# A change to a kernel

A Trainium2 kernel in raw Bass. Each change is traced through the code before it is run; then its result is given, and at the end why.

## The inputs

From the reference program:

~~~python
D_MODEL = 1024
BATCH = 1
SEQ = 512
DEPTH = 1
HEAD_DIM = 64
ATTN_GROUPS = ((128, 1), (512, 4), (2048, 16))
ATTN_HEADS_PER_GROUP = 4
ATTN_HEADS = ATTN_HEADS_PER_GROUP * len(ATTN_GROUPS)
ATTN_WIDTH = ATTN_HEADS * HEAD_DIM
ATTN_OUT_WIDTH = ATTN_HEADS_PER_GROUP * HEAD_DIM
ATTN_BLOCK = 128
ROPE_THETA = 500000.0
ROPE_DIM = HEAD_DIM // 4
RWKV_HEADS = D_MODEL // HEAD_DIM
RWKV_WIDTH = RWKV_HEADS * HEAD_DIM
DECAY_LORA = 64
ICLR_LORA = 64
GATE_LORA = 128
D_FF = 4 * D_MODEL
NORM_EPS = 1e-6
GN_EPS = 64e-5
NEG_INF = -1e30
SPLITS = (ATTN_WIDTH, ATTN_WIDTH, ATTN_WIDTH,
          RWKV_WIDTH, RWKV_WIDTH, RWKV_WIDTH,
          DECAY_LORA, ICLR_LORA, GATE_LORA,
          D_MODEL, D_MODEL)
ATTN_QKV_WIDTH = 3 * ATTN_WIDTH
SHIFT_WIDTH = 3 * RWKV_WIDTH + DECAY_LORA + ICLR_LORA + GATE_LORA
IN_WIDTH = sum(SPLITS)
DEPTH_2 = 2
PLE_DIM = 256
Q_BLOCK = 128
EPS = 1e-6
MLA_HEADS = 8
MLA_Q_RANK = 256
MLA_KV_RANK = 128
MLA_NOPE = 64
MLA_ROPE = 32
def setup_inputs(seed=0):
    out = dict(first_inputs(seed))
    for name, value in second_inputs(seed + 1).items():
        if name != "x":
            out[name + "_2"] = value
    return out
def setup_inputs(seed=0):
    import zlib
    import numpy as np
    out = dict(_drawn_inputs(seed))
    spreads = {}
    factors = {'norm_ffn_pre': 3.283,
     'iclr_a0': 5.085,
     'gn_w': 3.936,
     'gn_b': 5.45,
     'g_q_lora_2': 8.0,
     'g_kv_lora_2': 6.906,
     'g_mla_q_2': 8.0,
     'g_mla_k_2': 8.0,
     'g_diff_q_2': 4.142,
     'g_diff_k_2': 4.327,
     'lam_q1_2': 3.19,
     'lam_q2_2': 8.0,
     'lam_k2_2': 4.911,
     'g_win_q_2': 8.0,
     'g_win_k_2': 8.0,
     'conv_b_2': 4.649,
     'g_ple_in_2': 5.987}
    for name, (base, spread) in spreads.items():
        noise = np.random.default_rng([zlib.crc32(name.encode()), seed]).standard_normal(out[name].shape)
        drawn = base * np.exp(spread * noise) if base else spread * noise
        out[name] = jnp.asarray(drawn.astype(out[name].dtype))
    for name, factor in factors.items():
        out[name] = (out[name] * factor).astype(out[name].dtype)
    return out
~~~

## The kernel

This version passes the check below. Parts that the changes do not touch are left out, as marked.

~~~python
from contextlib import ExitStack
import numpy as np
import concourse.bass as bass
from concourse import mybir
F32 = mybir.dt.float32
F32R = mybir.dt.float32r
I32 = mybir.dt.int32
ALU = mybir.AluOpType
ACT = mybir.ActivationFunctionType
AX = mybir.AxisListType.X
P = 128
T = 512
NQ = T // P
D = 1024
KD = D // P
TILES = 8
# ... lines 17 to 20 left out
AH, HD = 12, 64
# ... lines 22 to 54 left out
def tile_of(name, layer, row, col, rows=P, cols=P, at_row=0, at_col=0):
    return (name, layer, row, rows, col, cols, at_row, at_col)
def weight_plan():
# ... lines 58 to 61 left out
    def four(tag, tiles, k=KD, row=0):
        assert len(tiles) == 4
        for t in range(k):
            for name, layer, col in tiles:
                plan.append((tag, [tile_of(name, layer, row + t * P, col)]))
# ... lines 67 to 86 left out
        for part in KRV:
# ... lines 88 to 123 left out
        for half in range(2):
# ... lines 125 to 187 left out
    at, n = {}, 0
    for name, cols in [("c", 8), ("ada_b", 48), ("norm_mix_pre", 8), ("norm_mix_post", 8), ("norm_ffn_pre", 8),
                       ("norm_ffn_post", 8), ("shift_mu", 26), ("decay_w0", 8), ("iclr_a0", 8), ("k_k", 8),
                       ("k_a", 8), ("r_k", 8), ("gn_w", 8), ("gn_b", 8)]:
        at[name] = n
        n += cols
    for name, cols in [("g_mix_2", 8), ("g_q_lora_2", 2), ("g_kv_lora_2", 1), ("g_mla_q_2", 1), ("g_mla_k_2", 1),
                       ("g_diff_q_2", 1), ("g_diff_k_2", 1), ("lam_q1_2", 1), ("lam_k1_2", 1), ("lam_q2_2", 1),
                       ("lam_k2_2", 1), ("g_diff_out_2", 1), ("g_win_q_2", 1), ("g_win_k_2", 1), ("win_sink_2", 8),
                       ("g_ffn_2", 8), ("conv_w_2", 66), ("conv_b_2", 22), ("g_ple_2", 8), ("g_ple_in_2", 8)]:
# ... lines 198 to 201 left out
C_IDENT, C_ONES, C_PAIR, C_MASK4, C_LOW1, C_LOW1T, C_EYE, C_LEVEL = 0, 128, 256, 384, 896, 960, 1024, 1088
# ... lines 203 to 209 left out
def constants():
    c = np.zeros((P, C_END), np.float32)
    i = np.arange(P)
    row, col = i[:, None], i[None, :]
# ... lines 214 to 251 left out
    for at, d in ((M_MOD4, 4), (M_MOD16, 16)):
# ... lines 253 to 256 left out
class Signals:
    def __init__(self, nc, ctx):
        self.nc, self.ctx, self.of = nc, ctx, {}
    def __getitem__(self, name):
        if name not in self.of:
            self.of[name] = self.ctx.enter_context(self.nc.semaphore(name))
        return self.of[name]
class Counts:
    def __init__(self, eng, sem, step):
        self.eng, self.sem, self.last = eng, sem, step
# ... lines 267 to 271 left out
    def up(self, name):
        self.raised[name] = self.raised.get(name, 0) + 1
        self.last = name
        return 1
    def own(self):
        return self.value(self.last, self.raised[self.last])
    def due(self, name, n=1):
        self.seen[name] = self.seen.get(name, 0) + n
        return self.value(name, self.seen[name])
# ... lines 281 to 303 left out
class Buffers:
    def __init__(self, nc, ctx, ncols, cols):
        def sb(name, shape, dt=F32):
            return ctx.enter_context(nc.sbuf_tensor(name, shape, dt))
        self.cols = cols
# ... lines 309 to 312 left out
        self.h_hi, self.h_lo = sb("h_hi", [P, KD, T], F32R), sb("h_lo", [P, KD, T], F32R)
        with nc.sbuf_tensor("plain", [P, 2 * KD + 8, T], F32) as plain:
# ... lines 315 to 318 left out
        self.const = sb("const", [P, C_END])
# ... lines 320 to 326 left out
        self.psum = {"a": ctx.enter_context(nc.psum_tensor("psum_a", [P, BANKS, T], F32)),
                     "d": ctx.enter_context(nc.psum_tensor("psum_d", [P, BANKS, T], F32))}
        c = self.const
        self.ident, self.ones = c[:, C_IDENT:C_IDENT + P], c[:, C_ONES:C_ONES + P]
# ... lines 331 to 333 left out
        ar, art = self.ar, self.art
# ... lines 335 to 342 left out
        self.A_C, self.A_SN, self.A_T = ar(38), ar(39), art(40, 4)
        self.ADA = ar(43)
        self.ADA_RAW = [ar(4 * i, 4) for i in range(KD - ADA_RING)]
        self.ADA_RAW += [self.plain[:, 4 * i:4 * i + 4].rearrange("p n t -> p (n t)") for i in range(ADA_RING)]
        self.N0 = Norm(self, 18)
        self.R_U = ar(0, width=2 * 513).rearrange("p (s n) -> p s n", s=2)
        self.R_PB = self.arena[:, 1028:1028 + 4 * 129].rearrange("p (c n) -> p c n", c=NQ)
        (self.R_R, self.R_K, self.R_V, self.R_T, self.R_SW, self.R_AA, self.R_CUM, self.R_KK) = (
            ar(4 + n) for n in range(8))
        spare = self.plain[:, 0:6].rearrange("p n t -> p (n t)")
        self.R_AR = [t.rearrange("p (c a t) -> p c a t", c=NQ, a=2) for t in (spare[:, 0:2 * T], ar(12, 2))]
        self.R_BH, self.R_KP, self.R_KH = (ar(14 + n) for n in range(3))
        self.R_BV, self.R_G = (ar(17), ar(43), self.plain[:, 4]), (ar(40), ar(44), self.plain[:, 5])
# ... lines 356 to 363 stand in the diff
        self.R_O = self.plain[:, KD:2 * KD]
        self.G_SG = [ar(n) for n in (0, 1, 2, 3, 8, 9, 10, 11)]
        self.G_M = art(30, 8)
        self.Y8, self.N1 = art(12, 8), Norm(self, 20)
        self.F_R, self.F_T = art(0, 4), ar(29)
        self.L_M, self.L_Q, self.L_K = art(0, 8), art(8, 4), art(12, 4)
        self.L_V, self.L_O = (ar(a, 4).rearrange("p (q n) -> p q n", q=NQ) for a in (16, 20))
        self.L_C, self.L_S, self.L_E, self.L_P = art(8, 3), art(24, 2), art(26, 4), art(30, 2)
        self.L_X, self.L_OT = art(24, 8), art(20, 4)
        self.L_PT = [[(slots(ar(4 * m + 2 * i, 2)),) for i in range(2)] for m in range(2)]
        self.L_GATE = [self.plain[:, at + n] for at in (0, KD) for n in range(BW // P, KD)]
        self.L_BIAS, self.L_E6 = self.plain[:, 2 * KD:2 * KD + 2], self.plain[:, 2 * KD + 2:]
        self.L_KRQ, self.L_ROWS = self.plain[:, 2 * KD + 3], (art(2, 2), self.L_E6[:, 0:2])
# ... lines 377 to 387 left out
    def ar(self, at, n=1, width=None):
        w = width if width is not None else n * T
        return self.arena[:, at * T:at * T + w]
# ... lines 391 to 393 left out
        at = (self.cols[name] if l is None else self.cols[name, l]) + k
        return self.par[:, at:at + 1]
    def pcs(self, name, n, l=None):
        at = self.cols[name] if l is None else self.cols[name, l]
# ... lines 398 to 405 left out
        self.ring, self.n, self.ps, self.full, self.free = ring, n, ps, full, free
class Pe(Counts):
    def __init__(self, eng, sem, b, plan):
        super().__init__(eng, sem, "pe_step")
        self.b, self.plan, self.at, self.old_block = b, plan, 0, False
# ... lines 411 to 413 left out
    def tile(self, ring):
        n = self.opened[ring]
        self.opened[ring] += 1
        return Tile(ring, n, self.b.psum[ring][:, n % BANKS], self.sem["full_" + ring], self.sem["free_" + ring])
    def emptied(self, tile):
        return self.value("full_" + tile.ring, tile.n + 1)
    def taken(self, tile):
        return self.value("full_" + tile.ring, tile.n + 1 + BANKS)
# ... lines 422 to 430 left out
        self.at = t + n
# ... lines 432 to 439 left out
def pe_product(pe, dst, tag, hi, lo, k, ready, part=None):
# ... lines 441 to 449 left out
        pe.eng.matmul(dst, wh, lo(t), start=False, stop=False)
        m = pe.eng.matmul(dst, wl, hi(t), start=False, stop=t == k - 1)
    return m
def pe_features(pe, ring, tag, act, k=KD, ready=None):
    tl = pe.tile(ring)
    pe.eng.wait_ge(tl.free, pe.emptied(tl))
    pe_product(pe, tl.ps, tag, *act, k, ready).then_inc(tl.full, pe.up("full_" + ring))
    return tl
def pe_four(pe, ring, tag, act, ready, k=KD):
    tiles = [pe.tile(ring) for _ in range(4)]
    pe.eng.wait_ge(tiles[-1].free, pe.emptied(tiles[-1]))
    for t in range(k):
        pe.eng.wait_ge(pe.sem[ready], pe.due(ready))
        for tl in tiles:
# ... lines 464 to 474 left out
def pe_tokens(pe, ring, tag, n, act, k=KD, between=None):
    tiles = [pe.tile(ring) for _ in range(NQ)]
# ... lines 477 to 495 left out
    tl = pe.tile(ring)
# ... lines 497 to 501 left out
    tl = pe.tile("a")
# ... lines 503 to 507 left out
    tl = pe.tile("d")
# ... lines 509 to 517 left out
    pe.eng.wait_ge(pe.sem["free_a"], pe.value("full_a", n0 + 1))
    for _ in range(n):
# ... lines 520 to 529 left out
def pe_norm_direct(pe, N):
    b, tiles = pe.b, [pe.tile("a") for _ in range(NQ)]
    pe.eng.wait_ge(tiles[-1].free, pe.emptied(tiles[-1]))
    after = pe.b.psum["d"][:, pe.opened["d"] % BANKS, 0:2 * P]
    pe.eng.wait_ge(pe.sem["free_d"], pe.value("full_d", pe.opened["d"] + 1))
    for t in range(KD):
        for _ in range(UNUSED[3]):
            pe.eng.matmul(after, b.ident, b.const[:, C_MASK4:C_MASK4 + 2 * P], start=True, stop=True)
        pe.eng.wait_ge(pe.sem["sq_direct"], pe.due("sq_direct"))
        for q, tl in enumerate(tiles):
# ... lines 540 to 545 left out
    tl = pe.tile("d")
    pe.eng.wait_ge(tl.free, pe.emptied(tl))
    for q in range(NQ):
        at = 188 + tiles[q].n % BANKS
# ... lines 550 to 559 left out
def pe_turned(pe, srcs):
    tl = pe.tile("a")
    pe.eng.wait_ge(tl.free, pe.emptied(tl))
    for q, s in enumerate(srcs):
        m = pe.eng.transpose(tl.ps[:, q * P:(q + 1) * P], s, pe.b.ident)
    m.then_inc(tl.full, pe.up("full_a"))
    return tl
def pe_gate(pe, n=1):
    for _ in range(n):
        pe_features(pe, "a", "gate2", of(pe.b.h_hi, pe.b.h_lo))
def halves_at(p, n_pairs, gates):
    n, at = 2 * gates, p - 1
    return (at + 1) * n // (n_pairs + 1) - at * n // (n_pairs + 1) if 0 <= at <= n_pairs else 0
def pe_gate_halves(pe, n):
    b = pe.b
    for _ in range(n):
        half, at = pe.gate_half, pe.at
        pe.gate_half = 1 - half
        cols = slice(half * T // 2, (half + 1) * T // 2)
        tl = pe.tile("a")
# ... lines 580 to 592 left out
def pe_attention(pe, units, lag=2, extra=None, late=None):
    n_units, turned, tl = len(units), {}, None
    pair = 2 if units[0].ready == "p_ready" else 1
    for s in range(n_units + lag + 1):
# ... lines 597 to 602 left out
        if 0 <= s - lag < n_units and units[s - lag].v:
# ... lines 604 to 607 left out
            blocks = [u.e[:, k * P:(k + 1) * P] for k in range(len(u.v))]
# ... lines 609 to 641 left out
    tl = pe.tile("d")
# ... lines 643 to 660 left out
    def __init__(self, scores, x, blocks, pt, scale=None, masks=None, dist=None, least=None):
        self.scores, self.x, self.blocks, self.pt = scores, x, blocks, pt
        self.scale, self.masks, self.dist, self.least = scale, masks, dist, least
class Step:
    def __init__(self, rows, products, pt, out, whole, sink=None):
        self.rows, self.products, self.pt = rows, products, pt
        self.out, self.whole, self.sink = out, whole, sink
def slots_of(pt, slot, n):
    for part in pt:
# ... lines 670 to 676 left out
def step_of(n0, m, old, both, new, row, v, out, whole, pt, sink=None):
# ... lines 678 to 684 left out
    products = [([v(i, keys[k]) for i in range(2)], k, q0, q0 + nq) for k, q0, nq in order]
    return Step(rows, products, pt, out, whole, sink)
def steps_1(b):
    steps = []
    for f in range(GH // 2):
        for m in range(2):
            def row(n, i, q, mine, pt):
# ... lines 692 to 707 left out
def steps_mla(b, half):
    steps = []
    for f in range(2):
        for m in range(2):
            def row(n, i, q, mine, pt):
# ... lines 713 to 735 left out
def steps_win(b, l):
    steps = []
    for f in range(WH // 2):
        kv = 2 * f // (WH // WKV)
        for m in range(2):
            def row(n, i, q, mine, pt):
# ... lines 742 to 760 left out
def of(hi, lo, at=0):
    return (lambda t: hi[:, at + t, :]), (lambda t: lo[:, at + t, :])
# ... lines 763 to 767 left out
def pe_ada(pe, q0):
    tl = pe.tile("d")
    pe.eng.wait_ge(tl.free, pe.emptied(tl))
# ... lines 771 to 776 left out
    m.then_inc(tl.full, pe.up("full_d"))
def pe_ada_turn(pe):
    b, tl = pe.b, pe.tile("d")
    pe.eng.wait_ge(pe.sem["ada_rows"], pe.due("ada_rows"))
    pe.eng.wait_ge(tl.free, pe.emptied(tl))
    for i in range(NQ):
        m = pe.eng.transpose(tl.ps[:, i * P:(i + 1) * P], b.ADA[:, i * P:(i + 1) * P], b.ident)
    m.then_inc(tl.full, pe.up("full_d"))
# ... lines 785 to 799 left out
def pe_rwkv_value(pe):
    pe_features(pe, "a", "rkv", of(pe.b.h_hi, pe.b.h_lo))
def pe_rwkv_mean(pe):
    pe.eng.wait_ge(pe.output.free, pe.taken(pe.output))
    pe_plain(pe, "d", pe.b.pair, pe.b.R_Y)
def pe_rwkv_variance(pe):
    pe.eng.wait_ge(pe.sem["yc_sq"], pe.due("yc_sq"))
    pe_plain(pe, "a", pe.b.pair, pe.b.R_SQ)
ROWS = (slice(0, HD), slice(HD, P))
# ... lines 809 to 815 stand in the diff
    def first(self, c):
        pe, b = self.pe, self.b
        if c == 0:
            for tl in self.kept:
                pe.eng.wait_ge(tl.free, pe.taken(tl))
        else:
            pe.eng.wait_ge(self.new.free, pe.taken(self.new))
        self.state = b.R_WU[:, 2 + c % 2]
        tl = pe.tile("a")
        pe.eng.wait_ge(tl.free, pe.emptied(tl))
        if c:
            pe.eng.matmul(tl.ps[:, 0:P], self.AR[:, c, 0], self.state, start=True, stop=False)
        for r, u in self.heads(c):
            m = pe.eng.matmul(tl.ps[:, r], b.R_LM[:, u, 2], b.R_VN[:, c, r], start=c == 0,
                              stop=c == 0 or r is ROWS[1])
        m.then_inc(tl.full, pe.up("full_a"))
        self.w = tl
    def second(self, c):
        pe = self.pe
# ... lines 835 to 845 stand in the diff
        pe, b = self.pe, self.b
        pe.eng.wait_ge(self.u.free, pe.taken(self.u))
        if c < NQ - 1:
            new = self.new = pe.tile("d")
            pe.eng.wait_ge(new.free, pe.emptied(new))
            pe.eng.matmul(new.ps[:, 0:P], b.R_BN[:, c], self.U, start=True, stop=False)
            pe.eng.matmul(new.ps[:, 0:P], b.R_KN[:, c], b.R_VN[:, c], start=False, stop=True)\
                .then_inc(new.full, pe.up("full_d"))
        tl = pe.tile("a")
        pe.eng.wait_ge(tl.free, pe.emptied(tl))
        if c:
            pe.eng.matmul(tl.ps[:, 0:P], self.state, self.AR[:, c, 1], start=True, stop=False)
# ... lines 858 to 860 left out
        m.then_inc(tl.full, pe.up("full_a"))
        pe.output = tl
def pe_rwkv_start(pe, lhsT, rhs):
    tiles = [pe.tile("d") for _ in range(2)]
    pe.eng.wait_ge(tiles[1].free, pe.emptied(tiles[1]))
    for c in range(NQ):
        for tl, r in zip(tiles, ROWS):
            m = pe.eng.matmul(tl.ps[:, c * P:(c + 1) * P], lhsT(r, c), rhs(r, c), start=True, stop=True)
            if c == NQ - 1:
                m.then_inc(tl.full, pe.up("full_d"))
def pe_rwkv_maps(pe, j, chunks):
    b, AR = pe.b, pe.b.R_AR[j % 2]
    for c in chunks:
        tiles = [pe.tile("d") for _ in range(2)]
        pe.eng.wait_ge(tiles[1].free, pe.emptied(tiles[1]))
        for tl, r in zip(tiles, ROWS):
            pe.eng.matmul(tl.ps[:, 0:P], b.R_BH[r, c * P:(c + 1) * P], AR[r, c, 1], start=True, stop=True)
        for tl, r in zip(tiles, ROWS):
            pe.eng.matmul(tl.ps[:, P:3 * P], b.R_KH[r, c * P:(c + 1) * P], AR[r, c], start=True, stop=True)\
                .then_inc(tl.full, pe.up("full_d"))
# ... lines 881 to 887 stand in the diff
    pe_features(pe, "d", "branch", of(b.s_hi, b.s_lo, 2), 2)
    pe.eng.wait_ge(pe.sem["rk_ready"], pe.due("rk_ready"))
    pe_plain(pe, "d", b.pair, b.R_T)
    pe_rwkv_start(pe, lambda r, c: b.R_BH[r, c * P:(c + 1) * P], lambda r, c: AR[r, c, 0])
    tiles = [pe.tile("d") for _ in range(2)]
    pe.eng.wait_ge(tiles[1].free, pe.emptied(tiles[1]))
    for c in range(NQ):
        for half in ROWS:
            at = slice(c * P + half.start, c * P + half.stop)
            for tl, r in zip(tiles, ROWS):
                m = pe.eng.matmul(tl.ps[half, c * HD:(c + 1) * HD], AR[r, c, 0, half], b.R_BH[r, at],
                                  start=True, stop=True)
                if c == NQ - 1 and half is ROWS[1]:
                    m.then_inc(tl.full, pe.up("full_d"))
    if more:
# ... lines 903 to 914 stand in the diff
        tl = pe.tile("a")
        pe.eng.wait_ge(tl.free, pe.emptied(tl))
        for u in range(8):
            m = pe.eng.matmul(tl.ps[out, u * HD:(u + 1) * HD], lhsT(u), rhs(u), start=True, stop=True)
        m.then_inc(tl.full, pe.up("full_a"))
        return tl
    for k in range(1, 6):
        c = k - 1 if chain and k <= NQ else None
        if k == 1:
# ... lines 924 to 930 stand in the diff
            pe_rwkv_receptance(pe)
        if k == 4 and more:
            pe_rwkv_value(pe)
        if k in (2, 4) and not more:
            pe_features(pe, "a", "gate", H)
        if k == 5:
            if j:
                pe_rwkv_mean(pe)
# ... lines 939 to 962 stand in the diff
def pe_head_sums(pe, last, which, srcs, shared=None):
    if last:
        pe.eng.wait_ge(last.free, pe.taken(last))
    tl = pe.tile("a")
    pe.eng.wait_ge(tl.free, pe.emptied(tl))
    for g, src in enumerate(srcs):
        m = pe.eng.matmul(tl.ps[32 * g:32 * g + 32], which, src, start=True, stop=shared is None)
    if shared is not None:
        for g in range(len(srcs)):
            m = pe.eng.matmul(tl.ps[32 * g:32 * g + 32], which, shared, start=False, stop=True)
    m.then_inc(tl.full, pe.up("full_a"))
def pe_head_spread(pe, rows, n, width):
    pe.eng.wait_ge(pe.sem["head_inv"], pe.due("head_inv"))
    tiles = [pe.tile("d") for _ in range(n)]
    pe.eng.wait_ge(tiles[-1].free, pe.emptied(tiles[-1]))
    for g, tl in enumerate(tiles):
        part = slice(32 * g, 32 * g + 32)
        pe.eng.matmul(tl.ps[0:width], pe.b.spread[part, 0:width], rows[part], start=True, stop=True)\
            .then_inc(tl.full, pe.up("full_d"))
def pe_heads(pe, tag, n, v_tag, v_n, spread_at, gates):
    b, H = pe.b, of(pe.b.h_hi, pe.b.h_lo)
# ... lines 984 to 995 left out
    pe.eng.wait_ge(v.free, pe.taken(v))
def pe_mla_inputs(pe):
# ... lines 998 to 1000 left out
    pe.eng.wait_ge(c[3].free, pe.taken(c[3]))
    pe_plain(pe, "d", b.const[:, C_PERM2:C_PERM2 + P], b.L_KR)
    tl = pe.tile("a")
    pe.eng.wait_ge(tl.free, pe.emptied(tl))
    for g, tiles in enumerate(((0, 1), (2,))):
# ... lines 1006 to 1009 left out
    m.then_inc(tl.full, pe.up("full_a"))
# ... lines 1011 to 1016 left out
def pe_mla_heads(pe, half):
# ... lines 1018 to 1021 left out
    tiles = [pe_features(pe, "a", "uq", of(b.s_hi, b.s_lo), 2) for _ in range(4)]
# ... lines 1023 to 1025 left out
    for n in range(4):
        pe.eng.wait_ge(tiles[n].free, pe.taken(tiles[n]))
# ... lines 1028 to 1031 left out
    tl = pe.tile("d")
    pe.eng.wait_ge(tl.free, pe.emptied(tl))
    for q in range(NQ):
        m = pe.eng.transpose(tl.ps[:, q * P:(q + 1) * P], rows[:, 0, q * P:(q + 1) * P], b.ident)
    m.then_inc(tl.full, pe.up("full_d"))
    pe_head_spread(pe, rows[:, 1], 4, MQ)
    pe.eng.wait_ge(pe.sem["heads_ready"], pe.due("heads_ready"))
    pe.eng.wait_ge(v.free, pe.taken(v))
# ... lines 1040 to 1049 left out
def pe_layer(pe, l):
    b = pe.b
    H = of(b.h_hi, b.h_lo)
# ... lines 1053 to 1057 left out
    for half in range(2):
# ... lines 1059 to 1078 left out
        for _ in range(n):
# ... lines 1080 to 1086 left out
    def up(n_hidden):
        for n in range(2 * n_hidden):
            pe_features(pe, "a", "gate_up", H)
# ... lines 1090 to 1098 left out
    at, opened = pe.at, dict(pe.opened)
    with pe.loop(turns, w_ready=24, w_used=24, full_a=16, full_d=16, hid_lo=8):
        for half in range(2):
# ... lines 1102 to 1104 left out
    last = len(hidden_group(NG2 - 1))
# ... lines 1106 to 1112 left out
def pe_program(eng, sig, b, plan):
    pe = Pe(eng, sig, b, plan)
    H, O = of(b.h_hi, b.h_lo), of(b.o_hi, b.o_lo)
    pe.eng.wait_ge(pe.sem["c_silu"], pe.due("c_silu"))
    tl = pe.tile("d")
# ... lines 1118 to 1159 left out
        tl = pe.tile("d")
# ... lines 1161 to 1176 left out
    def up():
        for n in range(4):
            pe_features(pe, "a", "up1", H)
# ... lines 1180 to 1185 left out
    at, opened = pe.at, dict(pe.opened)
    with pe.loop(turns, w_ready=16, w_used=16, full_a=8, full_d=16, hid_lo=8):
        for half in range(2):
# ... lines 1189 to 1203 left out
    def bank(self):
        self.n += 1
        return self.b.psum["a"][:, (self.n - 1) % BANKS]
def act_square(a, N, k, t, src, src_ready=None):
# ... lines 1208 to 1216 left out
def act_squares(a, N, k, src, src_ready=None):
    for t in range(k):
        act_square(a, N, k, t, src, src_ready)
def act_norm_direct(a, N, src, width, dst, bias=None):
# ... lines 1221 to 1229 left out
        a.eng.wait_ge(a.sem["full_a"], a.due("full_a"))
# ... lines 1231 to 1236 left out
    for q in range(NQ):
        a.eng.sem_inc(a.sem["free_a"], a.up("free_a"))
    act_scaled(a, N, range(KD), dst, bias)
def act_root(a, width):
    a.eng.wait_ge(a.sem["full_a"], a.due("full_a"))
    a.eng.activation(a.b.col[:, 176:180], a.bank()[:, 0:NQ], ACT.Sqrt, bias=a.b.eps, scale=1.0 / width)\
        .then_inc(a.sem["free_a"], a.up("free_a"))
    a.eng.wait_ge(a.sem[a.last], a.own())
    a.eng.sem_inc(a.sem["std"], a.up("std"))
def act_norm(a, N, k, src, width, dst=None, bias=None, src_ready=None):
# ... lines 1247 to 1250 left out
def act_scaled(a, N, ts, dst, bias=None):
    for t in ts:
        a.eng.wait_ge(a.sem["scaled"], a.due("scaled"))
        if bias is None:
            a.eng.activation(dst(t), N.tmp[:, t % 4], ACT.Copy).then_inc(a.sem["act_hi"], a.up("act_hi"))
# ... lines 1256 to 1258 left out
def act_rwkv_copy(a, n):
    if n - 1 > 0:
        a.eng.wait_ge(a.sem["shifted"], a.value("shifted", n - 1))
    a.eng.wait_ge(a.sem["full_a"], a.due("full_a"))
    a.eng.wait_ge(a.sem[a.last], a.own())
    a.eng.activation(a.b.R_U[:, n % 2, 1:], a.bank(), ACT.Copy).then_inc(a.sem["free_a"], a.up("free_a"))
    a.eng.wait_ge(a.sem[a.last], a.own())
    a.eng.sem_inc(a.sem["u_ready"], a.up("u_ready"))
def act_rwkv_keys(a, j):
    b, n = a.b, 2 + 3 * j
    a.eng.wait_ge(a.sem["full_a"], a.due("full_a"))
    a.eng.wait_ge(a.sem[a.last], a.own())
    a.eng.activation(b.R_SW, a.bank(), ACT.Sigmoid, bias=b.pc("decay_w0", j))\
        .then_inc(a.sem["free_a"], a.up("free_a"))
    a.eng.wait_ge(a.sem["full_a"], a.due("full_a"))
    a.eng.wait_ge(a.sem[a.last], a.own())
    a.eng.activation(b.R_AA, a.bank(), ACT.Sigmoid, bias=b.pc("iclr_a0", j)).then_inc(a.sem["free_a"], a.up("free_a"))
# ... lines 1276 to 1298 left out
    a.eng.activation(b.R_KK, b.R_K, ACT.Square, scale=b.pc("k_k", j)).then_inc(a.sem["kk_sq"], a.up("kk_sq"))
def act_rwkv_length(a):
    b = a.b
    a.eng.wait_ge(a.sem["full_a"], a.due("full_a"))
    a.eng.wait_ge(a.sem[a.last], a.own())
    a.eng.activation(b.R_SW, a.bank(), ACT.Sqrt).then_inc(a.sem["free_a"], a.up("free_a"))
    a.eng.wait_ge(a.sem[a.last], a.own())
    a.eng.sem_inc(a.sem["kk_std"], a.up("kk_std"))
def act_first_gate(a, dst):
    a.eng.wait_ge(a.sem["full_a"], a.due("full_a"))
    a.eng.wait_ge(a.sem[a.last], a.own())
    a.eng.activation(dst, a.bank(), ACT.Sigmoid).then_inc(a.sem["free_a"], a.up("free_a"))
    a.eng.wait_ge(a.sem[a.last], a.own())
    a.eng.sem_inc(a.sem["gate_ready"], a.up("gate_ready"))
def act_rwkv_chunk(a, dst):
    a.eng.wait_ge(a.sem["full_a"], a.due("full_a"))
    a.eng.wait_ge(a.sem[a.last], a.own())
    a.eng.activation(dst, a.bank()[:, 0:P], ACT.Copy).then_inc(a.sem["free_a"], a.up("free_a"))
def act_rwkv(a, j):
    b = a.b
    W, U, Y = b.R_WU[:, 0], b.R_WU[:, 1], [b.R_Y[:, c * P:(c + 1) * P] for c in range(NQ)]
    more = j + 1 < KD
    a.eng.wait_ge(a.sem["full_a"], a.due("full_a"))
    a.eng.wait_ge(a.sem[a.last], a.own())
    a.eng.activation(b.R_G[j % 3], a.bank(), ACT.Copy).then_inc(a.sem["free_a"], a.up("free_a"))
    act_first_gate(a, b.x[:, j])
    if more:
        act_rwkv_keys(a, j + 1)
# ... lines 1327 to 1333 stand in the diff
            act_rwkv_decays(a)
            act_rwkv_copy(a, 2 + 3 * (j + 1) + 1)
        if k == 4 and more:
            act_rwkv_copy(a, 2 + 3 * (j + 1) + 2)
        if k in (2, 4) and not more:
# ... lines 1339 to 1345 left out
            act_rwkv_length(a)
    for dst in (b.R_VN, b.R_BN, b.R_KN):
        a.eng.wait_ge(a.sem["full_a"], a.due("full_a"))
        a.eng.wait_ge(a.sem[a.last], a.own())
        a.eng.activation(dst, a.bank().rearrange("p (c n) -> p c n", c=NQ), ACT.Copy)\
# ... lines 1351 to 1357 stand in the diff
            .then_inc(a.sem["free_a"], a.up("free_a"))
    if j:
        act_rwkv_deviation(a)
def act_late_gate(a, n):
    a.eng.wait_ge(a.sem["full_a"], a.due("full_a"))
    a.eng.wait_ge(a.sem[a.last], a.own())
    a.eng.activation(a.b.G_SG[n], a.bank(), ACT.Sigmoid).then_inc(a.sem["free_a"], a.up("free_a"))
# ... lines 1365 to 1371 left out
def act_rwkv_deviation(a):
    b = a.b
    a.eng.wait_ge(a.sem["full_a"], a.due("full_a"))
    a.eng.wait_ge(a.sem[a.last], a.own())
    a.eng.activation(b.R_STD, a.bank(), ACT.Sqrt, bias=b.gn_eps, scale=1.0 / HD)\
        .then_inc(a.sem["free_a"], a.up("free_a"))
    a.eng.wait_ge(a.sem[a.last], a.own())
    a.eng.sem_inc(a.sem["gn_std"], a.up("gn_std"))
def act_rwkv_high(a, j):
# ... lines 1381 to 1383 left out
    a.eng.activation(b.o_hi[:, j], b.R_O[:, j], ACT.Copy).then_inc(a.sem["act_hi"], a.up("act_hi"))
def act_rwkv_tail(a):
    b = a.b
    W, U, Y = b.R_WU[:, 0], b.R_WU[:, 1], [b.R_Y[:, c * P:(c + 1) * P] for c in range(NQ)]
# ... lines 1388 to 1402 left out
def act_gate(a, n=1):
    b = a.b
    for _ in range(n):
        if a.gate == 0 and a.counts["merged"] > 0:
            a.eng.wait_ge(a.sem["merged"], a.value("merged", a.counts["merged"]))
        a.eng.wait_ge(a.sem["full_a"], a.due("full_a"))
        a.eng.wait_ge(a.sem[a.last], a.own())
        a.eng.activation(b.L_GATE[a.gate], a.bank(), ACT.Copy).then_inc(a.sem["free_a"], a.up("free_a"))
        a.gate += 1
def act_gate_halves(a, n):
    b = a.b
    for _ in range(n):
        cols = slice(a.gate_half * T // 2, (a.gate_half + 1) * T // 2)
        a.eng.wait_ge(a.sem["full_a"], a.due("full_a"))
        a.eng.wait_ge(a.sem[a.last], a.own())
        a.eng.activation(b.L_GATE[a.gate][:, cols], a.bank()[:, cols], ACT.Copy).then_inc(a.sem["free_a"], a.up("free_a"))
# ... lines 1419 to 1426 left out
def act_rows(a, steps, high, gates=None, hold=False):
    b, pairs = a.b, [st.rows[2 * q:2 * q + 2] for st in steps for q in range(2)]
    for p in range(len(pairs) + 4):
# ... lines 1430 to 1442 left out
        if 0 <= p - 2 < len(pairs):
            for u in pairs[p - 2]:
                for k, dst in u.pt:
                    a.eng.wait_ge(a.sem["full_a"], a.due("full_a"))
                    a.eng.wait_ge(a.sem[a.last], a.own())
                    a.eng.activation(dst, a.bank()[:, 0:dst.shape[1] * P].rearrange("p (k t) -> p k t", t=P), ACT.Copy)\
                        .then_inc(a.sem["free_a"], a.up("free_a"))
        for f in range(len(steps) // 2):
# ... lines 1451 to 1455 left out
            a.eng.activation(high(f), steps[2 * f].whole, ACT.Copy).then_inc(a.sem["act_hi"], a.up("act_hi"))
# ... lines 1457 to 1473 left out
                a.eng.wait_ge(a.sem["full_a"], a.due("full_a"))
                a.eng.wait_ge(a.sem[a.last], a.own())
                a.eng.activation(u.pt[:, b0 * P:b0 * P + w], a.bank()[:, 0:w], ACT.Copy)\
                    .then_inc(a.sem["free_a"], a.up("free_a"))
def act_head_root(a, dst, rows, width, name):
    a.eng.wait_ge(a.sem["full_a"], a.due("full_a"))
    a.eng.wait_ge(a.sem[a.last], a.own())
    a.eng.activation(dst[0:rows], a.bank()[0:rows], ACT.Sqrt, bias=a.b.eps[0:rows], scale=1.0 / width)\
        .then_inc(a.sem["free_a"], a.up("free_a"))
# ... lines 1483 to 1495 left out
        a.eng.wait_ge(a.sem["full_a"], a.due("full_a"))
        a.eng.wait_ge(a.sem[a.last], a.own())
        a.eng.activation(b.L_V[:, q, 0:v_width], a.bank()[:, 0:v_width], ACT.Copy)\
            .then_inc(a.sem["free_a"], a.up("free_a"))
def act_twice(a, dst, sq, rows, gain=None):
    a.eng.wait_ge(a.sem["full_a"], a.due("full_a"))
    ps = a.bank()
# ... lines 1503 to 1506 left out
    a.eng.activation(sq[0:rows], ps[0:rows], ACT.Square).then_inc(a.sem["free_a"], a.up("free_a"))
# ... lines 1508 to 1513 left out
    a.eng.wait_ge(a.sem["full_a"], a.due("full_a"))
    ps = a.bank()
# ... lines 1516 to 1532 left out
        a.eng.wait_ge(a.sem["full_a"], a.due("full_a"))
        a.eng.wait_ge(a.sem[a.last], a.own())
        a.eng.activation(b.L_K[0:MQ, n], a.bank()[0:MQ], ACT.Copy).then_inc(a.sem["free_a"], a.up("free_a"))
# ... lines 1536 to 1541 left out
        a.eng.wait_ge(a.sem["full_a"], a.due("full_a"))
        a.eng.wait_ge(a.sem[a.last], a.own())
        a.eng.activation(b.L_V[:, q, half * 256:half * 256 + 256], a.bank()[:, 0:256], ACT.Copy)\
            .then_inc(a.sem["free_a"], a.up("free_a"))
# ... lines 1546 to 1556 left out
        a.eng.wait_ge(a.sem["full_a"], a.due("full_a"))
# ... lines 1558 to 1580 left out
def act_layer(a, l, ins):
    b, N = a.b, a.b.N1
    h, _ = of(b.h_hi, b.h_lo)
# ... lines 1584 to 1768 left out
class Dve(Counts):
# ... lines 1770 to 1772 left out
    def bank(self):
        self.n += 1
        return self.b.psum["d"][:, (self.n - 1) % BANKS]
    def each(self, mask, n):
        return mask.unsqueeze(1).to_broadcast([P, n, mask.shape[1]])
# ... lines 1778 to 1858 left out
def dve_ada(v, first, last):
# ... lines 1860 to 1864 left out
    else:
        v.eng.tensor_tensor(b.ADA, b.ADA, v.bank(), ALU.add).then_inc(v.sem["free_d"], v.up("free_d"))
# ... lines 1867 to 1869 left out
def dve_ada_turn(v, r):
# ... lines 1871 to 1875 left out
    v.eng.tensor_tensor(out, turned, bias, ALU.add).then_inc(v.sem["free_d"], v.up("free_d"))
# ... lines 1877 to 1917 left out
def dve_rwkv_prepare(v, j):
    b, AR, E = v.b, v.b.R_AR[j % 2], v.b.R_E[j % 2]
# ... lines 1920 to 1937 left out
def dve_rwkv_state(v, j, c):
# ... lines 1939 to 1942 left out
    if c:
# ... lines 1944 to 1950 left out
        v.eng.tensor_tensor(new, own, pre, ALU.add).then_inc(v.sem["free_d"], v.up("free_d"))
    else:
        v.eng.wait_ge(v.sem["full_d"], v.due("full_d"))
        v.eng.wait_ge(v.sem[v.last], v.own())
        v.eng.scalar_tensor_tensor(new, v.bank()[:, 0:P], e, b.pair, ALU.mult, ALU.mult)\
            .then_inc(v.sem["free_d"], v.up("free_d"))
def dve_rwkv_maps(v, chunks):
    b, mask3 = v.b, v.b.const[:, C_MASK4 + P:C_MASK4 + T]
    for c in chunks:
        for u in (c, NQ + c):
            v.eng.wait_ge(v.sem["full_d"], v.due("full_d"))
            v.eng.wait_ge(v.sem[v.last], v.own())
# ... lines 1963 to 1969 stand in the diff
    v.eng.wait_ge(v.sem["full_d"], v.due("full_d"))
    v.eng.wait_ge(v.sem[v.last], v.own())
    v.eng.tensor_tensor(b.x[:, j], v.bank(), b.x[:, j], ALU.mult).then_inc(v.sem["free_d"], v.up("free_d"))
    v.eng.wait_ge(v.sem["full_d"], v.due("full_d"))
# ... lines 1974 to 1981 stand in the diff
        v.eng.tensor_tensor(b.R_LM[:, us, 0], v.bank().rearrange("p (u t) -> p u t", u=4), v.each(strict, 4), ALU.mult)\
            .then_inc(v.sem["free_d"], v.up("free_d"))
    for us in (slice(0, 4), slice(4, 8)):
        v.eng.wait_ge(v.sem["full_d"], v.due("full_d"))
        v.eng.wait_ge(v.sem[v.last], v.own())
        v.eng.tensor_tensor(b.R_TN[:, us], v.bank()[:, 0:4 * HD].rearrange("p (u t) -> p u t", u=4), low1[:, us], ALU.mult)\
# ... lines 1988 to 2003 stand in the diff
            dve_rwkv_normed(v, j - 2)
            dve_rwkv_mixed(v, j - 2)
        if k == 4 and more:
            for step in (4, 8, 9):
                dve_rwkv_input(v, j + 1, step)
        if k == 5:
# ... lines 2010 to 2030 stand in the diff
def dve_rwkv_centered(v):
    b = v.b
    v.eng.wait_ge(v.sem["full_d"], v.due("full_d"))
    v.eng.wait_ge(v.sem[v.last], v.own())
    v.eng.scalar_tensor_tensor(b.R_YC, v.bank(), -1.0 / HD, b.R_Y, ALU.mult, ALU.add)\
        .then_inc(v.sem["free_d"], v.up("free_d"))
# ... lines 2037 to 2059 left out
def dve_rows(v, steps, high, low, extra=None, hold=False):
    b, pairs, base = v.b, [st.rows[2 * q:2 * q + 2] for st in steps for q in range(2)], v.counts.get("e_done", 0)
    for p in range(len(pairs) + 5):
        if p < len(pairs):
            parts = [u.masks or [b.zero.to_broadcast([P, T]) if u.dist is None else u.dist] for u in pairs[p]]
            at, least = [0, 0], [FLOOR if u.least is None else u.least for u in pairs[p]]
            for k in range(len(parts[0])):
                for i, u in enumerate(pairs[p]):
# ... lines 2068 to 2070 left out
                    v.eng.tensor_tensor_reduce(out=u.x[:, at[i]:at[i] + w], in0=v.bank()[:, 0:w], in1=parts[i][k], scale=1.0, scalar=least[i], op0=ALU.add, op1=ALU.max, accum_out=u.top)\
                        .then_inc(v.sem["free_d"], v.up("free_d"))
# ... lines 2073 to 2099 left out
        if p % 2 == 0 and 0 <= p // 2 - 2 < len(steps):
# ... lines 2101 to 2106 left out
            v.eng.tensor_tensor(st.out, ps[:, 0:2 * P], st.out, ALU.mult).then_inc(v.sem["free_d"], v.up("free_d"))
# ... lines 2108 to 2627 left out
def build(nc, ins, out, plan):
    blocks = len(plan) // TILES
    cols, ncols = param_columns()
    with ExitStack() as ctx:
# ... lines 2632 to 2638 left out
        block = ctx.enter_context(nc.Block())
        @block.sync
        def _(eng):
# ... lines 2642 to 2671 left out
        def _(eng):
# ... lines 2673 to 2690 left out
        def _(eng):
            pe_program(eng, sig, b, plan)
        @block.scalar
        def _(eng):
            act_program(eng, sig, b, ins)
        @block.vector
        def _(eng):
# ... lines 2698 to 2708 left out
def pack_params(inputs):
    cols, n = param_columns()
# ... lines 2711 to 2727 left out
def kernel(**inputs):
# ... lines 2729 to 2732 left out
    const, masks = constants()
# ... lines 2734 to 2753 left out
~~~

## The check

Each version is built for the chip and then run in the instruction-level simulator with its race detector on. The run must end, and the outputs must be finite and agree with the reference within bounds. A version can fail by a data race, a semaphore race, a deadlock, NaN or inf, wrong values, a read of memory that it has not written, or a refusal by the build. The simulator fills memory that was never written with NaN and refuses most reads of bytes that still belong to an earlier tile.

## Change 1, to the kernel above

~~~diff
--- before.py
+++ after.py
@@ -356,8 +356,8 @@
         self.R_VN, self.R_BN, self.R_KN = (ar(18 + n).rearrange("p (c n) -> p c n", c=NQ) for n in range(3))
         self.R_LM = ar(21, 8).rearrange("p (u m t) -> p u m t", u=8, m=4)
         self.R_Z, self.R_TN = (ar(a).rearrange("p (u t) -> p u t", u=8) for a in (29, 30))
-        self.R_TC = [ar(a).rearrange("p (u t) -> p u t", u=8) for a in (31, 32)]
-        self.R_T6 = [ar(a).rearrange("p (u t) -> p u t", u=8) for a in (33, 34)]
+        self.R_TW = self.plain[:, 6].rearrange("p (u t) -> p u t", u=8)
+        self.R_TF = [ar(a, 2).rearrange("p (u t) -> p u t", u=8) for a in (31, 33)]
         self.R_E = (self.col[:, 156:159], self.col[:, 172:175])
         self.R_WU = ar(35, width=1024).rearrange("p (s n) -> p s n", s=8)
         self.R_Y, self.R_YC, self.R_SQ, self.R_STD = (ar(n) for n in (37, 38, 41, 42))
@@ -809,7 +809,7 @@
 class PeChain:
     def __init__(self, pe, j, kept):
         self.pe, self.b, self.j, self.kept, self.new = pe, pe.b, j, kept, None
-        self.AR, self.TC, self.T6 = self.b.R_AR[j % 2], self.b.R_TC[j % 2], self.b.R_T6[j % 2]
+        self.AR, self.TF = self.b.R_AR[j % 2], self.b.R_TF[j % 2]
         self.W, self.U = self.b.R_WU[:, 0], self.b.R_WU[:, 1]
     def heads(self, c):
         return [(ROWS[i], NQ * i + c) for i in range(2)]
@@ -835,11 +835,8 @@
         pe.eng.wait_ge(self.w.free, pe.taken(self.w))
         tl = pe.tile("a")
         pe.eng.wait_ge(tl.free, pe.emptied(tl))
-        upper, lower = ROWS
         for r, u in self.heads(c):
-            pe.eng.matmul(tl.ps[upper, r], self.TC[upper, u], self.W[upper, r], start=True, stop=True)
-        for r, u in self.heads(c):
-            m = pe.eng.matmul(tl.ps[lower, r], self.T6[:, u], self.W[:, r], start=True, stop=True)
+            m = pe.eng.matmul(tl.ps[:, r], self.TF[:, u], self.W[:, r], start=True, stop=True)
         m.then_inc(tl.full, pe.up("full_a"))
         self.u = tl
     def third(self, c):
@@ -881,7 +878,7 @@
     return tiles[1]
 def pe_rwkv(pe, j, chain):
     b = pe.b
-    H, AR, TC, LT = of(b.h_hi, b.h_lo), b.R_AR[j % 2], b.R_TC[j % 2], b.R_LM[:, :, 0]
+    H, AR, TF, LT = of(b.h_hi, b.h_lo), b.R_AR[j % 2], b.R_TF[j % 2], b.R_LM[:, :, 0]
     more = j + 1 < KD
     pe_features(pe, "a", "g2", of(b.s_hi, b.s_lo, 1), 1)
     pe_features(pe, "a", "gate", H)
@@ -903,12 +900,24 @@
         pe_rwkv_keys(pe, j + 1)
     else:
         pe_features(pe, "a", "gate", H)
-    def blocks(lhsT, rhs):
+    def products(lhsT, rhs):
+        tiles = [pe.tile("d") for _ in range(2)]
+        pe.eng.wait_ge(tiles[1].free, pe.emptied(tiles[1]))
+        for v in range(4):
+            for n, (row, out) in enumerate(((0, 0), (1, 1), (0, 1), (1, 0))):
+                m = pe.eng.matmul(tiles[row].ps[ROWS[out], v * HD:(v + 1) * HD], lhsT(v, row, out), rhs(v, row, out),
+                                  start=True, stop=True)
+                if v == 3 and n >= 2:
+                    m.then_inc(tiles[row].full, pe.up("full_d"))
+        return tiles[1]
+    def block(t, v, row, out):
+        return t[ROWS[row], 2 * v + out]
+    def diagonal(src):
         tl = pe.tile("d")
         pe.eng.wait_ge(tl.free, pe.emptied(tl))
         for u in range(8):
             for r in ROWS:
-                m = pe.eng.matmul(tl.ps[r, u * HD:(u + 1) * HD], lhsT(r, u), rhs[r, u], start=True, stop=True)
+                m = pe.eng.matmul(tl.ps[r, u * HD:(u + 1) * HD], src[r, u], b.ident[r, r], start=True, stop=True)
         m.then_inc(tl.full, pe.up("full_d"))
         return tl
     def corner(out, lhsT, rhs):
@@ -924,7 +933,8 @@
             pe.eng.wait_ge(pe.sem["t_ready"], pe.due("t_ready"))
         else:
             pe.eng.wait_ge(normal.free, pe.taken(normal))
-        z = blocks(lambda r, u: LT[r, u, r], b.R_TN)
+        z = products(lambda v, row, out: LT[ROWS[row], 2 * v + out, ROWS[row]], lambda *at: block(b.R_TN, *at))
+        inverse = pe_turned(pe, [b.R_TN[:, 2 * v:2 * v + 2].rearrange("p u t -> p (u t)") for v in range(4)])
         if c is not None:
             chain.first(c)
         if k == 2 and more:
@@ -939,24 +949,22 @@
             for src in (b.R_V, b.R_BH, b.R_KH):
                 turned = pe_turned(pe, [src[:, q * P:(q + 1) * P] for q in range(NQ)])
             pe_rwkv_maps(pe, j, (0, 1))
-        if k == 1:
-            pe.eng.wait_ge(pe.sem["t_ready"], pe.due("t_ready"))
+        pe.eng.wait_ge(inverse.free, pe.taken(inverse))
         pe.eng.wait_ge(z.free, pe.taken(z))
-        normal = blocks(lambda r, u: TC[r, u], b.R_Z)
+        normal = products(lambda *at: block(b.R_TW, *at), lambda *at: block(b.R_Z, *at))
         if c is not None:
             chain.second(c)
-        last = blocks(lambda r, u: b.R_Z[r, u], TC)
-        if c is not None:
             chain.third(c)
         if k == 3 and more:
             pe_rwkv_length(pe)
     upper, lower = ROWS
     pe.eng.wait_ge(normal.free, pe.taken(normal))
     z = corner(lower, lambda u: LT[upper, u, lower], lambda u: b.R_TN[upper, u])
+    last = diagonal(b.R_TN)
     maps = pe_rwkv_maps(pe, j, (2, 3))
     pe.eng.wait_ge(last.free, pe.taken(last))
     pe.eng.wait_ge(z.free, pe.taken(z))
-    last = corner(upper, lambda u: b.R_Z[lower, u], lambda u: b.R_T6[j % 2][lower, u])
+    last = corner(upper, lambda u: b.R_Z[lower, u], lambda u: TF[lower, u, HD:])
     if j:
         pe_rwkv_variance(pe)
     return PeChain(pe, j, (turned, maps, last))
@@ -1327,7 +1335,12 @@
     else:
         a.eng.wait_ge(a.sem["rk_ready"], KD)
         act_late_gate(a, 0)
-    for k in range(1, NQ + 1):
+    for k in range(1, NQ + 2):
+        a.eng.wait_ge(a.sem["full_a"], a.due("full_a"))
+        a.eng.wait_ge(a.sem[a.last], a.own())
+        a.eng.activation(b.R_TW, a.bank().rearrange("p (u t) -> p u t", u=8), ACT.Copy).then_inc(a.sem["free_a"], a.up("free_a"))
+        if k > NQ:
+            continue
         if j:
             act_rwkv_chunk(a, W)
         if k == 2 and more:
@@ -1351,7 +1364,7 @@
             .then_inc(a.sem["free_a"], a.up("free_a"))
     if j:
         act_rwkv_centered(a)
-    for part, dst in ((slice(HD, P), b.R_Z[HD:P]), (slice(0, HD), b.R_T6[j % 2][0:HD])):
+    for part, dst in ((slice(HD, P), b.R_Z[HD:P]), (slice(0, HD), b.R_TF[j % 2][0:HD, :, HD:])):
         a.eng.wait_ge(a.sem["full_a"], a.due("full_a"))
         a.eng.wait_ge(a.sem[a.last], a.own())
         a.eng.activation(dst, a.bank()[part].rearrange("p (u t) -> p u t", u=8), ACT.Copy)\
@@ -1963,7 +1976,7 @@
             v.eng.tensor_tensor(b.R_LM[:, u, 1:].rearrange("p m t -> p (m t)"), v.bank()[:, 0:3 * P], mask3, ALU.mult)\
                 .then_inc(v.sem["free_d"], v.up("free_d"))
 def dve_rwkv(v, j):
-    b, TC = v.b, v.b.R_TC[j % 2]
+    b, TF = v.b, v.b.R_TF[j % 2]
     more = j + 1 < KD
     dve_rwkv_prepare(v, j)
     v.eng.wait_ge(v.sem["gate_ready"], v.due("gate_ready"))
@@ -1974,8 +1987,9 @@
     v.eng.wait_ge(v.sem[v.last], v.own())
     v.eng.tensor_tensor(b.R_BV[j % 3], v.bank(), b.R_V, ALU.mult).then_inc(v.sem["free_d"], v.up("free_d"))
     strict = b.const[:, C_MASK4:C_MASK4 + P]
-    low1, low1t, eye = (v.each(b.const[:, at:at + HD], 8) for at in (C_LOW1, C_LOW1T, C_EYE))
-    eight = lambda ps: ps.rearrange("p (u t) -> p u t", u=8)
+    low1, eye = (v.each(b.const[:, at:at + HD], 8) for at in (C_LOW1, C_EYE))
+    eight, four = (lambda ps: ps.rearrange("p (u t) -> p u t", u=8)), (lambda ps: ps[:, 0:4 * HD].rearrange("p (v t) -> p v t", v=4))
+    every = lambda t, half: t.rearrange("p (v i) t -> p v i t", i=2)[:, :, half]
     for us in (slice(0, 4), slice(4, 8)):
         v.eng.wait_ge(v.sem["full_d"], v.due("full_d"))
         v.eng.wait_ge(v.sem[v.last], v.own())
@@ -1988,16 +2002,12 @@
             .then_inc(v.sem["free_d"], v.up("free_d"))
     v.eng.wait_ge(v.sem[v.last], v.own())
     v.eng.tensor_tensor(b.R_TN, b.R_TN, eye, ALU.add).then_inc(v.sem["t_ready"], v.up("t_ready"))
-    for r in ROWS:
-        v.eng.wait_ge(v.sem[v.last], v.own())
-        v.eng.tensor_tensor(TC[r], b.R_LM[r, :, 0, r], low1t[r], ALU.mult).then_inc(v.sem["dve_step"], v.up("dve_step"))
-    v.eng.wait_ge(v.sem[v.last], v.own())
-    v.eng.tensor_tensor(TC, TC, eye, ALU.add).then_inc(v.sem["t_ready"], v.up("t_ready"))
     for k in range(1, 6):
-        level = v.each(b.const[:, C_LEVEL + (k - 1) * HD:C_LEVEL + k * HD], 8)
-        v.eng.wait_ge(v.sem["full_d"], v.due("full_d"))
-        v.eng.wait_ge(v.sem[v.last], v.own())
-        v.eng.tensor_tensor(b.R_Z, eight(v.bank()), level, ALU.mult).then_inc(v.sem["free_d"], v.up("free_d"))
+        level = v.each(b.const[:, C_LEVEL + (k - 1) * HD:C_LEVEL + k * HD], 4)
+        for half in range(2):
+            v.eng.wait_ge(v.sem["full_d"], v.due("full_d"))
+            v.eng.wait_ge(v.sem[v.last], v.own())
+            v.eng.tensor_tensor(every(b.R_Z, half), four(v.bank()), level, ALU.mult).then_inc(v.sem["free_d"], v.up("free_d"))
         if k == 2 and more:
             dve_rwkv_input(v, j + 1, 2)
         if k == 2 and j >= 2:
@@ -2010,21 +2020,24 @@
             if j:
                 dve_rwkv_centered(v)
             dve_rwkv_maps(v, (0, 1))
-        for dst in (b.R_TN, TC) if k < 5 else (b.R_TN,):
+        for half in range(2):
+            dst = every(b.R_TN, half)
             v.eng.wait_ge(v.sem["full_d"], v.due("full_d"))
             v.eng.wait_ge(v.sem[v.last], v.own())
-            v.eng.tensor_tensor(dst, dst, eight(v.bank()), ALU.add).then_inc(v.sem["free_d"], v.up("free_d"))
-        if k == 5:
-            v.eng.wait_ge(v.sem["full_d"], v.due("full_d"))
-            ps, step = eight(v.bank()), "dve_step"
-            for r, dst in zip(ROWS, (TC, b.R_T6[j % 2])):
-                v.eng.wait_ge(v.sem[v.last], v.own())
-                v.eng.tensor_tensor(dst[r], TC[r], ps[r], ALU.add).then_inc(v.sem[step], v.up(step))
-                step = "free_d"
+            v.eng.tensor_tensor(dst, dst, four(v.bank()), ALU.add).then_inc(v.sem["free_d"], v.up("free_d"))
         if j and k < NQ:
             dve_rwkv_state(v, j - 1, k - 1)
         if k in (1, 3) and more:
             dve_rwkv_input(v, j + 1, k)
+    if j < 2:
+        v.eng.wait_ge(v.sem[v.last], v.own())
+        v.eng.memset(TF[HD:P, :, 0:HD], 0.0).then_inc(v.sem["dve_step"], v.up("dve_step"))
+    v.eng.wait_ge(v.sem["full_d"], v.due("full_d"))
+    ps, step = eight(v.bank()), "dve_step"
+    for r, cols in zip(ROWS, ROWS):
+        v.eng.wait_ge(v.sem[v.last], v.own())
+        v.eng.tensor_copy(TF[r, :, cols], ps[r]).then_inc(v.sem[step], v.up(step))
+        step = "free_d"
     dve_rwkv_maps(v, (2, 3))
     if more:
         dve_rwkv_input(v, j + 1, 7)
~~~

### Trace

1. Hunks in order.
- Buffers: `R_TC`, `R_T6` (slots 31 to 34) become `R_TF = ar(31, 2), ar(33, 2)` as [P, 8, 128]. New `R_TW = self.plain[:, 6]` as [P, 8, 64].
- `PeChain`: `second` uses one K=128, M=128 matmul per head from `TF[:, u]`.
- `pe_rwkv`: `blocks` gives way to `products` (two "d" tiles) and `diagonal` (one "d"). A transpose tile `inverse` (ring "a") appears every k, one `t_ready` wait goes, and `last` moves behind the loop.
- ACT: loop to k=5 with a copy into `R_TW`; the upper corner goes to `R_TF[..][0:HD, :, HD:]`.
- DVE: `TC` upkeep goes; Z and TN are drained as two half tiles; a memset for j < 2 and two `tensor_copy` into `TF`.

2. Shapes. `ar(31, 2)` is 1024 columns, 8 x 128, slots 31 and 32; `ar(33, 2)` is 33 and 34. `R_WU` begins at 35 and `R_TN` ends at 30, so nothing printed in the RWKV set overlaps. `plain[:, 6]` is 512 columns. The printed RWKV users of `plain` are `spare` 0:6, `R_BV`'s 4, `R_G`'s 5 and `R_O` 8:16. Slot 6 has no printed RWKV user; left-out lines could hold one.

3. Does the index shuffle of `z` match its drain? For (v, row, out), lhsT is `LT[ROWS[row], 2v+out, ROWS[row]]` and rhs `R_TN[ROWS[row], 2v+out]`. The result is Z for half `row`, unit 2v+out, at `tiles[row].ps[ROWS[out], v]`. DVE stores tile `half` by `every(b.R_Z, half)`, so R_Z[ROWS[a], 2v+b] holds Z(half b, unit 2v+a). The layout is deliberately swapped.

4. Does `normal` undo the swap? `pe_turned` transposes `R_TN[:, 2v:2v+2]`, 128 x 128: out row (i, t), column (r, s) equals TN[r s, 2v+i, t]. Hence R_TW[ROWS[i], 2v+r] is the transpose of TN(half r, unit 2v+i). With (v, row, out), lhsT.T is TN(half out, unit 2v+row), and rhs R_Z[ROWS[row], 2v+out] is Z(half out, unit 2v+row). The two agree. The product lands at `tiles[row].ps[ROWS[out], v]` and is added to R_TN[ROWS[out], 2v+row], which is half out, unit 2v+row. For v=3, row=1, out=0 that is unit 7, upper half: correct.

5. The level mask now meets other rows: row block a of the tile holds unit parity, not half. This is right only if both 64-row halves of `C_LEVEL` are equal. The level lines are left out; a 64-column mask formerly serving each diagonal half by local index suggests equality, but the printed lines do not prove it.

6. Final matrix. `diagonal` gives TN[r,u].T, copied to `TF[r, :, cols]`. The lower corner Z is L21 T11; `Z[lower].T @ TF[lower, u, HD:]` is (T22 L21 T11).T, stored in upper rows, columns HD:. That is the full transposed inverse provided rows HD:P, columns 0:HD are zero. Is that block zeroed in each buffer? j=0 clears TF[0], j=1 clears TF[1], and the later printed writers touch only the other three blocks. So `TF[:, u].T @ W[:, r]` is finite and correct for j=2..7 too.

7. Half completion in `products`: at v=3, n=2 is row 0's last matmul, n=3 is row 1's. Each tile's increment therefore sits on its own last matmul, and the Trainium skill's TensorE page says matmuls complete in program order. DVE may drain tile 0 while n=3 runs. For `z`, n=3 reads LT and R_TN while DVE writes R_Z: disjoint. For `normal`, n=3 reads R_TW and R_Z while DVE writes R_TN: disjoint.

8. PSUM: row tile 0 writes only tiles[0], row tile 1 only tiles[1], in separate banks. `diagonal` puts (upper, upper) and (lower, lower) in one bank but different quadrants, which the PSUM page of the Trainium skill allows. Columns reach 256 in `products` and 512 elsewhere: one bank each. Every matmul has start and stop, so cleared bits harm nothing.

9. "d" order for j>0, k=1: PE z, z, normal, normal, then `new` in `third(0)`. DVE: Z, Z, TN, TN, `dve_rwkv_state(.., 0)`. At k=4, c=3 opens no `new` and DVE skips state (k < NQ false). At k=5: z, z, mean, maps(0,1), normal, normal against Z, Z, centered, maps, TN, TN. Afterwards: diagonal, maps(2,3) against the copies, maps. The two copies share one `full_d` wait and one `free_d`, matching one tile.

10. "a" order: k=1 has inverse, then W, U, Y when chained; ACT has TW, then `act_rwkv_chunk(a, W)` and the rest. At k=2 receptance follows `first`, as in ACT. At k=5 PE opens inverse, three turned, corner, corner, variance; ACT copies TW, hits `continue`, then VN, BN, KN, the corners, deviation. Counts agree for j=0 as well, where no chain exists.

11. Deadlock through the new `inverse.free` wait? At k=3 ACT must have finished `act_rwkv_copy` of k=2, which waits `shifted`, n-1. DVE steps 1 and 2 precede the TN of k=2; for j>0 the old W wait needed the same. At k=5 ACT must finish the k=4 value copy, needing the key shift; DVE steps 2, 3 and 4 come before TN of k=4, with only step 7 after the loop. Which step raises `shifted` is left out; the order fits. At k=5 inverse plus three turned fill four "a" banks, and ACT drains them without DVE.

12. `t_ready`: one increment and one wait per j now. The wait precedes both z and the transpose. At k>1 `normal.free, pe.taken(normal)` names tiles[1], freed after both halves, so reads of R_TN follow both writes.

13. R_TW: ACT writes after `full_a` of inverse(k), which PE completes after normal(k-1)'s reads. PE reads after `inverse.free`. Across j the same chain holds. The first write comes after RWKV input products, so `ADA_RAW` users of `plain` are behind it in PE order.

14. TF hazards: at j, DVE writes TF[j%2], last read by chain j-2 within j-1; DVE has since waited on later `full_d`. The memset waits `own`, and the copies wait `own` in turn. ACT's upper-right block is disjoint from DVE's. `first(0)` waits `maps` (freed after the copies on DVE) and `last` (ACT's write), so `second` reads all four blocks settled.

15. R_Z's lower corner by ACT: PE had passed `normal.free` and DVE its k=5 Z writes. The next DVE write awaits a later z tile, behind the corner's reads. `diagonal` and the corner read R_TN; its next rewrite waits for later `full_d`. Operands are legal: F32 copies from PSUM, and memset at partition 64.

16. Weighing: no printed line fails. The riskiest new access is `R_TW` in `plain[:, 6]`, closed by `inverse.free, pe.taken(inverse)` before its reads and by `full_a` before its writes. Residual risk is a hidden user of `plain[:, 6]`, unequal level halves, or the order of `shifted`. The forecast is a pass.

Verdict before the run: it passes the check (chance of passing: 85 in 100).

### Result

The version passed the check. It also gave the right result on a Trainium2 chip.

## Why change 1 passed

A near version failed with a data race:

~~~text
PsumBankConflict: PSUM bank conflict (core 0): DVE READ(psum_d) and the earlier PE WRITE(psum_d) both use PSUM bank 5, partitions 64-95, and nothing orders them: the earlier instruction is PE instruction #1099 and engine DVE is only synchronized with PE instructions through #1098.
Prior Instruction I-1564 :  PE Matmult out=[dt.float32@psum_d_set+131776:[[2048, 64], [1, 64]]] in=[dt.float32@arena_set+15296:[[23040, 64], [1, 64]], dt.float32@plain_set+3520:[[12288, 64], [1, 64]]] start_tensor_calc=True stop_tensor_calc=True tile_size=(64, 64) tile_position=(0, 64)  update:S[full_d]++1
[cut]
~~~

From that version to this one:

~~~diff
--- before.py
+++ after.py
@@ -901,19 +901,16 @@
     else:
         pe_features(pe, "a", "gate", H)
-    def products(bank, out, lhsT, rhs):
+    def products(lhsT, rhs):
         tiles = [pe.tile("d") for _ in range(2)]
         pe.eng.wait_ge(tiles[1].free, pe.emptied(tiles[1]))
         for v in range(4):
-            for n, (half, other) in enumerate(((0, 0), (1, 1), (0, 1), (1, 0))):
-                tl = tiles[bank(half, other)]
-                m = pe.eng.matmul(tl.ps[ROWS[out(half, other)], v * HD:(v + 1) * HD], lhsT(v, half, other), rhs(v, half, other),
+            for n, (row, out) in enumerate(((0, 0), (1, 1), (0, 1), (1, 0))):
+                m = pe.eng.matmul(tiles[row].ps[ROWS[out], v * HD:(v + 1) * HD], lhsT(v, row, out), rhs(v, row, out),
                                   start=True, stop=True)
                 if v == 3 and n >= 2:
-                    m.then_inc(tl.full, pe.up("full_d"))
+                    m.then_inc(tiles[row].full, pe.up("full_d"))
         return tiles[1]
-    def straight(t, v, half, other):
-        return t[ROWS[half], 2 * v + other]
-    def crossed(t, v, half, other):
-        return t[ROWS[other], 2 * v + half]
+    def block(t, v, row, out):
+        return t[ROWS[row], 2 * v + out]
     def diagonal(src):
         tl = pe.tile("d")
@@ -937,6 +934,5 @@
         else:
             pe.eng.wait_ge(normal.free, pe.taken(normal))
-        z = products(lambda half, other: half, lambda half, other: other,
-                     lambda v, half, other: LT[ROWS[half], 2 * v + other, ROWS[half]], lambda *at: straight(b.R_TN, *at))
+        z = products(lambda v, row, out: LT[ROWS[row], 2 * v + out, ROWS[row]], lambda *at: block(b.R_TN, *at))
         inverse = pe_turned(pe, [b.R_TN[:, 2 * v:2 * v + 2].rearrange("p u t -> p (u t)") for v in range(4)])
         if c is not None:
@@ -956,6 +952,5 @@
         pe.eng.wait_ge(inverse.free, pe.taken(inverse))
         pe.eng.wait_ge(z.free, pe.taken(z))
-        normal = products(lambda half, other: other, lambda half, other: half,
-                          lambda *at: crossed(b.R_TW, *at), lambda *at: crossed(b.R_Z, *at))
+        normal = products(lambda *at: block(b.R_TW, *at), lambda *at: block(b.R_Z, *at))
         if c is not None:
             chain.second(c)
~~~

The easiest place to break was the last trip of `products`, where two PSUM tiles finish one matmul apart. DVE's `v.due("full_d")` counts increments, so the first must stand for `tiles[0]`. Now `tiles[row]` picks both output and semaphore. At v=3, n=2 is (row 0, out 1), the last write of `tiles[0]`. Then n=3 is (row 1, out 0), the last write of `tiles[1]`. The TensorE page has matmuls complete in program order, so each count follows its own tile's last write.

In the near version, `normal` chose its bank by `other`. At v=3, n=2 is (half 0, other 1), so it raised `full_d` for `tiles[1]`. DVE took that as `tiles[0]`, which n=3, (half 1, other 0), had still to write. The message fits: the matmul reads `plain` (so `R_TW`), has `tile_position=(0, 64)`, writes from partition 64, and is #1099 while DVE is synchronised only through #1098. The DVE read is likely the `four(v.bank())` add into `R_TN`; the excerpt does not print it.

The rule that two engines may not use one bank and quadrant at the same time comes from the message and the PSUM page; the count order comes from the code. Reindexing by `block` keeps the same products but issues (0, 1) before (1, 0) in bank terms.

The trace in hindsight. The forecast was right. Step 7 decided it: it put each increment on its own tile's last matmul, n=2 for row 0 and n=3 for row 1, and cleared the overlap with DVE. Step 8 called `diagonal` allowed because its quadrants differ, but the PSUM page also quotes a guide that different row tiles may not use one bank at the same time, while the collision measured there was in one bank and quadrant; the chip result is right, though that alone proves no rule. Step 5 (equal `C_LEVEL` halves), step 11 (`shifted`) and step 13 (`ADA_RAW` finished with `plain`) rested on left-out lines; the right result and the clean race check settle these for this version.

To carry over. When matmuls of several PSUM tiles are interleaved and share one counting semaphore, check that the tiles' last writes occur in the order in which the consumer takes the tiles, for every index mapping passed to the helper.
